# A change to a kernel

A Trainium2 kernel in Tile. Each change is traced through the code before it is run; then its result is given, and at the end why.

## The inputs

From the reference program:

~~~python
D_MODEL = 1024
BATCH = 1
SEQ = 512
DEPTH = 1
EPS = 1e-6
NEG_INF = -1e30
FORCE_SCORE = 1e4
N_BRANCH = 3
GMLP_WIDTH = 1024
GMLP_GROUPS = 4
GMLP_GROUP_DIM = GMLP_WIDTH // GMLP_GROUPS
GMLP_CHUNK = 128
NSA_HEADS = 16
NSA_KV_GROUPS = 4
NSA_HEAD_DIM = 64
NSA_HPG = NSA_HEADS // NSA_KV_GROUPS
NSA_Q_WIDTH = NSA_HEADS * NSA_HEAD_DIM
NSA_KV_WIDTH = NSA_KV_GROUPS * NSA_HEAD_DIM
CMP_BLOCK = 32
CMP_STRIDE = 16
CMP_HIDDEN = 256
SEL_BLOCK = 64
SEL_TOP_N = 16
WINDOW = 512
NSA_Q_CHUNK = 64
RNN_WIDTH = 1024
RNN_HEADS = 16
RNN_HEAD_DIM = RNN_WIDTH // RNN_HEADS
CONV_WIDTH = 4
LRU_C = 8.0
D_FF = -(-8 * D_MODEL // (3 * 256)) * 256
IN_SPLITS = (GMLP_WIDTH, GMLP_WIDTH, NSA_Q_WIDTH, 6 * NSA_KV_WIDTH, N_BRANCH * NSA_HEADS, RNN_WIDTH, RNN_WIDTH, N_BRANCH * D_MODEL)
D_IN = sum(IN_SPLITS)
kernel_name = "hybrid_gmlp_nsa_rglru_block"
~~~

The reference program's inputs, by name, type and shape:

~~~text
x: float32 [1, 512, 1024]
g_pre_mix: float32 [1, 1024]
g_post_mix: float32 [1, 1024]
g_pre_ffn: float32 [1, 1024]
g_post_ffn: float32 [1, 1024]
w_in: float32 [1, 1024, 9776]
gmlp_ln_g: float32 [1, 1024]
gmlp_ln_b: float32 [1, 1024]
gmlp_ws: float32 [1, 4, 128, 128]
gmlp_bs: float32 [1, 4, 128]
nsa_pe_k: float32 [1, 32, 64]
nsa_pe_v: float32 [1, 32, 64]
nsa_wk1: float32 [1, 2048, 256]
nsa_wk2: float32 [1, 256, 64]
nsa_wv1: float32 [1, 2048, 256]
nsa_wv2: float32 [1, 256, 64]
rnn_conv_w: float32 [1, 4, 1024]
rnn_conv_b: float32 [1, 1024]
rnn_wa: float32 [1, 16, 64, 64]
rnn_ba: float32 [1, 1024]
rnn_wx: float32 [1, 16, 64, 64]
rnn_bx: float32 [1, 1024]
rnn_lam: float32 [1, 1024]
w_br_a: float32 [1, 1024, 1024]
w_br_b: float32 [1, 1024, 1024]
w_br_c: float32 [1, 1024, 1024]
w_o: float32 [1, 1024, 1024]
w_ffn_in: float32 [1, 1024, 5632]
w_ffn_out: float32 [1, 2816, 1024]
~~~

## The kernel

This version passes the check below. Parts that the changes do not touch are left out, as marked.

~~~python
from contextlib import ExitStack
import concourse.bass as bass
import concourse.tile as tile
from concourse import mybir
from concourse._compat import with_exitstack
import concourse._compat as _compat
def _quiet(msg, *args, **kwargs):
    pass
_compat.warn_once_per_call_stack = _quiet
_compat.log.warn_once_per_call_stack = _quiet
try:
    import concourse.bass as _b
    _b.log.warn_once_per_call_stack = _quiet
except Exception:
    pass
F32 = mybir.dt.float32
F32R = mybir.dt.float32r
I32 = mybir.dt.int32
AF = mybir.ActivationFunctionType
OP = mybir.AluOpType
PSUM = bass.MemoryType.PSUM
S = 512
D = 1024
NK = 8
G = 4
NCMP = 31
NFF = 22
EPS = 1e-6
GELU_K = 0.044715
GELU_C = 0.7978845608028654
V_PRE, V_POST, V_PREF, V_POSTF, V_LNG, V_LNB = 0, 8, 16, 24, 32, 40
V_CW, V_CB, V_BA, V_BX, V_LAM = 48, 80, 88, 96, 104
NVEC = 112
T_XR, T_U, T_CMP, T_QKV, T_MG = 0, 16, 24, 28, 40
OUT_SHAPE = (S, D)
@with_exitstack
def hybrid_block(ctx: ExitStack, tc: tile.TileContext, A, out):
    nc = tc.nc
    V, SC, GP, PE, SY = nc.vector, nc.scalar, nc.gpsimd, nc.tensor, nc.sync
    const = ctx.enter_context(tc.tile_pool(name="const", bufs=1))
    mid = ctx.enter_context(tc.tile_pool(name="mid", bufs=1))
    stage = ctx.enter_context(tc.tile_pool(name="stage", bufs=2))
    merge = ctx.enter_context(tc.tile_pool(name="merge", bufs=1))
    wts = ctx.enter_context(tc.tile_pool(name="wts", bufs=2))
    big = ctx.enter_context(tc.tile_pool(name="big", bufs=1))
    phase = [None]
    TAGS = {"h": 4, "y": 4, "m": 2}
    PHASES = ({"slab": 3, "wab": 2, "vt": 2, "xc": 1, "tg": 2}, {"q": 2, "k": 1, "v": 1, "P": 2, "yb": 2, "mask": 1, "q32": 2, "tg": 1, "pc": 1},
              {"mo": 4, "x": 2, "gb": 1, "f": 1, "fx": 1})
    BANKS = [{"mm": 6, "tr": 2}, {"mm": 2, "sc": 2, "tr": 3, "o": 1}, {"mm": 6, "tr": 2}]
    psum = [None, None, None]
    def next_banks(i):
        if psum[0]:
            psum[0].__exit__(None, None, None)
        psum[0] = tc.tile_pool(name=f"psum{i}", bufs=1, space=PSUM, reuse_waits="tile")
        psum[1:] = psum[0].__enter__(), BANKS[i]
    def next_phase(i):
        if phase[0]:
            phase[0].__exit__(None, None, None)
        phase_pool.clear()
        phase[0] = tc.tile_pool(name=f"phase{i}", bufs=1, reuse_waits="tile")
        pool = phase[0].__enter__()
        for t in PHASES[i]:
            phase_pool[t] = (pool, PHASES[i][t])
    phase_pool = {}
    cnt = [0]
    def nm(s):
        cnt[0] += 1
        return f"{s}_{cnt[0]}"
    def slab(name, dt=F32, tag="slab", shape=(4, S)):
        pool, bufs = (merge if tag == "m" else big, TAGS[tag]) if tag in TAGS else phase_pool[tag]
        return pool.tile([128, *shape], dt, tag=tag, name=nm(name), bufs=bufs)
    def row(name, dt=F32, tag="row"):
        pool, bufs = phase_pool[tag] if tag in phase_pool else (mid, 6)
        return pool.tile([128, S], dt, tag=tag, name=nm(name), bufs=bufs)
    def bank(tag):
        return psum[1].tile([128, S], F32, tag=tag, name=nm(tag), bufs=psum[2][tag])
    class Pair:
        def __init__(self, name, dt=F32, tag="slab"):
            self.t = [slab(name, dt, tag) for _ in range(2)]
        def __getitem__(self, k):
            return self.t[k // 4][:, k % 4, :]
    def f32(ap):
        return ap.bitcast(F32)
    def split(src, hi, lo, lo_eng=None):
        res["hi"] = SC.activation(hi, src, AF.Copy)
        e = lo_eng or V
        if e is GP:
            GP.tensor_sub(lo, src, f32(hi))
        else:
            res["lo"] = V.tensor_sub(lo, src, f32(hi))
    res = {}
    wlist = []
    def w_in(*tiles):
        wlist.extend((A["w_in"][t], None) for t in tiles)
    def w_branch(i, j0=0, j1=8):
        for j in range(j0, j1):
            w_in(T_MG + 8 * i + j)
            wlist.append((A["w_br"][i, j], None))
    wlist += [(A["w_v"][i], None) for i in range(8)]
    w_in(T_CMP, *range(0, 8, 2), *range(1, 8, 2), *range(8, 16, 2), *range(9, 16, 2), T_CMP + 1)
    wlist.append((A["w_gate"], "gate"))
    w_in(T_CMP + 2, T_CMP + 3)
    w_in(T_MG + 16, T_MG + 17)
    for j in range(8):
        wlist.append((A["w_br"][2, j], None))
        if j < 6:
            w_in(T_MG + 18 + j)
    w_in(*range(T_U, T_U + 8), *range(T_QKV, T_QKV + 3))
    wlist += [(A["w_vp"][0, i], None) for i in range(2)]
    FILL = (3, 2, 3, 8)
    fill = []
    for j in range(8):
        fill += [(A["w_in"][T_MG + j], None), (A["w_br"][0, j], None)]
    for g in range(G):
        wlist += fill[:FILL[g]]
        fill = fill[FILL[g]:]
        if g < G - 1:
            w_in(*range(T_QKV + 3 * g + 3, T_QKV + 3 * g + 6))
        if g == 1:
            wlist += [(A["w_vp"][1, i], None) for i in range(2)]
    w_branch(1)
    wlist += [(A["w_o"][k], t) for k, t in enumerate(["h"] * 4 + ["f"] + ["m"] * 2 + [None])]
    HEAD, LAST, LASTV = 2, 2, 2
    WAIT, STEP = (5, 6, 7), (1, 1, 2)
    wlist += [(A["w_fi"][i], None if i < 2 else "h") for i in range(2 * HEAD)]
    wstop = [len(wlist)]
    NS = 9
    NP = NFF // 2 - NS
    wlist += [(A["w_fo"][i], "y" if i < 2 else None) for i in range(NP)]
    wfirst_half = len(wlist)
    wlist += [(A["w_fo"][NFF // 2 + i], "y" if NP - LAST <= i < NP - 2 else None) for i in range(NP)]
    wready = {}
    wnext = [0]
    wfirst = []
    def wload(upto):
        while wnext[0] < min(upto, wstop[0]):
            i = wnext[0]
            ap, tag = wlist[i]
            raw = stage.tile([128, 1024], F32, tag="raw", name=nm("raw"), bufs=2)
            parts = [slice(0, 512), slice(512, 1024)] if i == 0 else [slice(0, 1024)]
            for n, p in enumerate(parts):
                res["ld"] = (SC if i == n == 0 else SY).dma_start(raw[:, p], ap[:, p])
                if i == 0:
                    x_in(n + 1)
            if tag == "gate":
                hi = lo = wts.tile([128, 1024], F32R, tag="hi", name=nm("hi"), bufs=3)
                SC.activation(hi, raw, AF.Copy)
                r, h = (t.rearrange("p (k m) -> p k m", m=128)[:, :, 64:] for t in (raw, hi))
                V.tensor_sub(h, r, f32(h))
                wready[i] = (hi, lo)
                wnext[0] += 1
                continue
            if tag:
                u = slab("u", F32R, tag, (2, 1024))
                hi, lo = u[:, 0], u[:, 1]
            else:
                hi = wts.tile([128, 1024], F32R, tag="hi", name=nm("hi"), bufs=3)
                lo = wts.tile([128, 1024], F32R, tag="lo", name=nm("lo"), bufs=3)
            todo = [(raw[:, p], hi[:, p], lo[:, p], V) for p in parts]
            if i == 0:
                wfirst.extend(todo)
            else:
                split(*todo[0])
            wready[i] = (hi, lo)
            wnext[0] += 1
    wcur = [0]
    def unit():
        i = wcur[0]
        wcur[0] += 1
        wload(i + 3)
        return wready.pop(i)
    def passes(ps, hi, lo, xh, xl, m=128, n0=0, n1=S):
        t = 0
        for k in range(NK):
            for w, x in ((hi, xh), (hi, xl), (lo, xh)):
                res["mm"] = PE.matmul(ps[:m, n0:n1], w[:, k * 128:k * 128 + m], x[k][:, n0:n1], start=(t == 0),
                          stop=(t == 3 * NK - 1))
                t += 1
                if t % 6 == 0 and t < 3 * NK:
                    yield
    def half_passes(ps, hi, lo, i):
        t = 0
        n = slice(256 * i, 256 * i + 256)
        for k in range(NK):
            x = res["A"][i, k // 4]
            for w, l in ((hi, 0), (hi, 1), (lo, 0)):
                res["mm"] = PE.matmul(ps[:, n], w[:, k * 128:k * 128 + 128], x[:, l, k % 4, :], start=(t == 0),
                                      stop=(t == 3 * NK - 1))
                t += 1
                if t % 6 == 0 and t < 3 * NK:
                    yield
    def matrix(ps, xh, xl, m=128):
        hi, lo = unit()
        yield from passes(ps, hi, lo, xh, xl, m)
    next_phase(0)
    next_banks(0)
    def const0(shape, name):
        return phase_pool["slab"][0].tile(shape, F32, name=name, bufs=1)
    xt = Pair("xt", tag="m")
    def x_in(k):
        SY.dma_start(xt[k], A["xT"][:, k, :])
    x_in(0)
    vec = const0([128, NVEC], "vec")
    SY.dma_start(vec, A["vec"])
    wload(1)
    ones = const0([128, 128], "ones")
    V.memset(ones, 1.0)
    warm = const.tile([128, 1], F32, name="warm")
    V.memset(warm, 0.0)
    SC.activation(warm, warm, AF.Exp)
    ident = const.tile([128, 128], F32, name="ident")
    GP.memset(ident, 0.0)
    GP.affine_select(ident, ident, pattern=[[-1, 128]], compare_op=OP.not_equal, fill=1.0,
                     base=0, channel_multiplier=1)
    cmask = const.tile([128, 4, 32], F32, name="cmask")
    GP.memset(cmask, 0.0)
    GP.affine_select(cmask, cmask, pattern=[[128, 4], [-16, 32]], compare_op=OP.is_ge,
                     fill=-1e30, base=-31, channel_multiplier=1)
    V.memset(cmask[:, :, 31:32], -1e30)
    seen = const.tile([128, 1], F32, name="seen")
    GP.memset(seen, 1.0)
    GP.affine_select(seen, seen, pattern=[[0, 1]], compare_op=OP.is_ge, fill=0.0, base=-31,
                     channel_multiplier=1)
    eps = const.tile([128, 1], F32, name="eps")
    V.memset(eps, EPS)
    def rsqrt(dst, src, n, scale, eps):
        a = const.tile([128, 8], F32, tag="rs_a", name=nm("rs_a"), bufs=2)[:, :n]
        ib = const.tile([128, 8], I32, tag="rs_i", name=nm("rs_i"), bufs=2)[:, :n]
        t = const.tile([128, 8], F32, tag="rs_t", name=nm("rs_t"), bufs=2)[:, :n]
        V.tensor_scalar(a, src, scale, eps, op0=OP.mult, op1=OP.add)
        V.tensor_scalar(ib, a.bitcast(I32), 1, None, op0=OP.logical_shift_right)
        V.tensor_scalar(dst.bitcast(I32), ib, -1.0, float(0x5F3759DF), op0=OP.mult, op1=OP.add)
        for _ in range(3):
            V.tensor_mul(t, dst, dst)
            V.scalar_tensor_tensor(t, t, -0.5, a, op0=OP.mult, op1=OP.mult)
            V.scalar_tensor_tensor(dst, t, 1.5, dst, op0=OP.add, op1=OP.mult)
    def spread(ps, col):
        for c in range(4):
            PE.matmul(ps[:, c * 128:(c + 1) * 128], col[:, c:c + 1].to_broadcast([128, 128]), ident,
                      start=True, stop=True)
    pw = bank("mm")
    for _ in range(11):
# ... lines 244 to 246 left out
    def scaled(k):
        g = vec[:, V_PRE + k:V_PRE + k + 1]
        SC.activation(gh[k], xt[k], AF.Copy, scale=g)
        V.scalar_tensor_tensor(gl[k], xt[k], g, f32(gh[k]), op0=OP.mult, op1=OP.subtract)
# ... lines 251 to 266 left out
    ssx = const.tile([128, 4], F32, name="ssx")
    rstd = const.tile([128, 4], F32, name="rstd")
    rmul = const.tile([128, 3, 4], F32, name="rmul")
# ... lines 270 to 329 left out
    def gelu2(x, dst, c=None):
        s = row("gs")
        SC.activation(s, x, AF.Square, scale=GELU_K ** 0.5 if c is None else rmul[:, 0, c:c + 1])
        V.scalar_tensor_tensor(s, s, 1.0, x, op0=OP.add, op1=OP.mult)
        SC.activation(s, s, AF.Tanh, scale=GELU_C if c is None else rmul[:, 1, c:c + 1])
        V.scalar_tensor_tensor(dst, s, 1.0, x, op0=OP.add, op1=OP.mult)
    wab = {}
    def load_wab():
        raw = slab("wabr", shape=(NK, 2, 128))
# ... lines 339 to 353 left out
    def xr_tile(b, c):
# ... lines 355 to 360 left out
        def cw(w):
            return vec[:, V_CW + 8 * w + k:V_CW + 8 * w + k + 1]
# ... lines 363 to 366 left out
        X = [row("x0", F32R), row("x1", F32R)]
# ... lines 368 to 407 left out
    def rec_scan(b):
        r = rec[b]
        for c in range(4):
            k = 4 * b + c
            a, t, ti = (r[n][:, c, :] for n in ("R", "T", "TI"))
            V.scalar_tensor_tensor(t, a, 1.0, t, op0=OP.add, op1=OP.mult)
            V.tensor_mul(t, t, ti)
            yield
            V.tensor_tensor_scan(ti, a, t, 0.0, op0=OP.mult, op1=OP.add)
            yield
    def rg_tile(b, c):
        ps = bank("mm")
        yield from matrix(ps, hh, hl)
        gelu2(ps, rec[b]["GG"][:, c, :])
        rec[b]["gelu"] = c + 1
    def rec_out(b):
        yc["h", b], yc["l", b] = slab("ych", F32R, "y"), slab("ycl", F32R, "y")
        for c in range(4):
            while rec[b].get("gelu", 0) <= c:
                yield
            y = row("yc32")
            V.tensor_mul(y, rec[b]["TI"][:, c, :], rec[b]["GG"][:, c, :])
            split(y, yc["h", b][:, c, :], yc["l", b][:, c, :])
            yield
# ... lines 432 to 446 left out
    def v_half(f):
# ... lines 448 to 450 left out
        def product(c, i, kk, t, hi, lo):
            k = 2 * i + kk
            x, w = ((gh, hi), (gl, hi), (gh, lo))[t]
            res["mm"] = PE.matmul(b[c], x[k][:, c * 128:(c + 1) * 128], w[:, kk * 512:kk * 512 + 512],
                                  start=(k == 0 and t == 0), stop=(k == NK - 1 and t == 2))
        for i in range(4 - LASTV):
            hi, lo = unit()
            if f == 0:
# ... lines 459 to 464 left out
            for c in range(4):
# ... lines 466 to 468 left out
                yield
        us = [unit() for _ in range(LASTV)]
        for c in range(4):
            for i in range(LASTV):
                for kk in range(2):
                    for t in range(3):
                        product(c, 4 - LASTV + i, kk, t, *us[i])
                yield
            gelu2(b[c], gm["v"][c // 2][:, c % 2, f * 512:f * 512 + 512], c)
    def v_norm():
        st = const0([128, 4, 2, 6], "bnst")
        ag = const.tile([128, 4, 2], F32, name="bnag")
        sd = const.tile([128, 2, 4], F32, name="bnsd")
# ... lines 482 to 491 left out
        for c in range(4):
            v = gm["v"][c // 2][:, c % 2, :]
            V.tensor_scalar(v, v, sd[:, 0, c:c + 1], sd[:, 1, c:c + 1], op0=OP.mult, op1=OP.add)
            yield
    sums = tc.dram_tile([NS, 2, 128, 2, 512], F32, name="sums")
    def sums_prep(first):
        r = {}
        for _ in range(first):
            yield
        for s in range(NS + 1):
            if s:
                x = r[s - 1]
                with tc.issue_after(res["lo"].ins):
                    V.tensor_sub(x[:, 1, 0], x[:, 1, 1], x[:, 1, 0])
                V.tensor_add(x[:, 0, 0], x[:, 0, 0], x[:, 1, 0])
                V.tensor_tensor(x[:, :, 1], x[:, :, 1], x[:, 0:1, 0].to_broadcast([128, 2, 512]), op=OP.subtract)
                for i in range(2):
                    SY.dma_start(sums[s - 1, i], x[:, :, i])
            if s < NS:
                x = r[s] = slab("fo", shape=(2, 2, 512))
                for n in range(2):
                    with tc.issue_after(res["ld"].ins):
                        SY.dma_start(x[:, n].rearrange("p a n -> p (a n)"), A["w_fo"][n * (NFF // 2) + NFF // 2 - NS + s])
            yield
            yield
    ya = {}
    def u_tile(j):
# ... lines 519 to 530 left out
        cb = mid.tile([128, 1, 128], F32, tag="cb", name=nm("cb"), bufs=2)
# ... lines 532 to 541 left out
    gates = const.tile([128, 4, 64], F32, name="gates")
    kcb = const.tile([128, G, 64], F32, name="kcb")
    vch = const.tile([128, S], F32R, name="vch")
    vcl = const.tile([128, S], F32R, name="vcl")
# ... lines 546 to 566 left out
    def cmp_tile(i):
# ... lines 568 to 571 left out
        X = comp[kv][:, :, :, 1:33]
# ... lines 573 to 585 left out
    def compress(kv):
# ... lines 587 to 593 left out
        X = comp[kv]
# ... lines 595 to 611 left out
        pb = mid.tile([128, 2, 1], F32, tag="pb", name=nm("pb"), bufs=2)
# ... lines 613 to 651 left out
    at = {}
# ... lines 653 to 656 left out
    def behind(gen):
        for i, _ in enumerate(gen):
            if i == 2 and pending:
                pending.pop(0)()
            yield
    def q_tile(g, p):
        if p == 0:
            at[g] = dict(q=slab("q", F32R, "q"), q32=[None, None])
        Q = at[g]["q"]
# ... lines 666 to 676 left out
    def k_tile(g):
        K = slab("K", F32R, "k", (2, 2, S))
        at[g]["k"] = K
        ps = bank("mm")
        yield from behind(matrix(ps, hh, hl))
        for br in range(2):
            own, other = slice(64 * br, 64 * br + 64), slice(64 - 64 * br, 128 - 64 * br)
            SC.activation(K[own, 0, br, :], ps[own], AF.Copy)
            V.tensor_sub(K[own, 1, br, :], ps[own], f32(K[own, 0, br, :]))
            SY.dma_start(f32(K[other, :, br, :]), f32(K[own, :, br, :]))
        yield
    def v_pair(n):
        us = [unit() for _ in range(2)]
        bs = [bank("mm") for _ in range(2)]
        for c in range(4):
# ... lines 692 to 700 left out
            if c == 1:
                while n == 1 and 1 not in done:
                    yield
                VV = slab("V", F32R, "v", (4, 2, 2, 2, 64))
# ... lines 705 to 711 left out
    def cmp_probs(g):
# ... lines 713 to 720 left out
        P = at[g]["pc"] = row("pc", tag="pc").rearrange("p (a h n) -> p a h n", a=4, h=4)
        P3 = P.rearrange("p a h n -> p (a h) n")
        st = mid.tile([128, 2, 4, 4], F32, tag="pcst", name=nm("pcst"), bufs=2)
# ... lines 724 to 737 left out
    def late(g):
        return 3 if g < G - 1 else 2
    def cmp_values(g):
        P = at[g]["pc"]
# ... lines 742 to 744 left out
        PT = [row("pct", F32R) for _ in range(2)]
# ... lines 746 to 760 left out
    class Unit:
        po = {}
        def __init__(self, g, a, brs):
            self.g, self.a, self.brs, self.n = g, a, brs, 128 * (a + 1)
            self.blocks = [(br, kt) for br in brs for kt in range(a + 1)]
            self.last = (1, a)
            self.pt = {}
        def part(self, j, br):
            o = self.brs.index(br) * self.n
            return self.T[:, j, o:o + self.n]
        def scores(self, j):
            g, a, n, brs = self.g, self.a, self.n, self.brs
            w = len(brs)
            if j == 0:
                self.T = slab("P", tag="P")
                self.st = mid.tile([128, 3, 4, w], F32, tag="ast", name=nm("ast"), bufs=3)
# ... lines 777 to 788 left out
            if j == 3:
# ... lines 790 to 796 left out
                for b, br in enumerate(brs):
                    o = b * n
                    t = self.T[:, own:4, o:o + n]
                    V.tensor_tensor(t, t, st[:, 2, own:4, b:b + 1].to_broadcast([128, 4 - own, n]), op=OP.mult)
        def turn(self, br, kt):
            pt = bank("tr")
            for j in range(4):
                PE.transpose(pt[:, j * 128:(j + 1) * 128], self.part(j, br)[:, kt * 128:(kt + 1) * 128], ident)
            ph, pl = row("ph", F32R), row("pl", F32R)
            split(pt, ph, pl)
            self.pt[br, kt] = ph, pl
# ... lines 808 to 830 left out
    def mask_in():
        mask[0] = slab("mask", tag="mask", shape=(S,))
        GP.memset(mask[0], 0.0)
        GP.affine_select(mask[0][:, 384:], mask[0][:, 384:], pattern=[[-1, 128]], compare_op=OP.is_ge,
                         fill=-1e30, base=0, channel_multiplier=1)
    def attention(fills):
        slot = [0]
        LAG_T, LAG_V, LAG_C, LAG_K = 3, 3, 2, 3
        def steps(g, slots):
            units = [Unit(g, 0, (0, 1)), Unit(g, 1, (0, 1))] + [Unit(g, a, (br,)) for a in range(2, 4) for br in range(2)]
            SQ = [(n, j) for n in range(len(units)) for j in range(4)]
            TQ = [(n, b) for n, u in enumerate(units) for b in u.blocks]
            VQ = list(TQ)
# ... lines 844 to 847 left out
            while SQ or TQ or VQ:
# ... lines 849 to 852 left out
                while room > 0:
# ... lines 854 to 857 left out
                    elif TQ and sdone.get(TQ[0][0], 1e9) + LAG_T <= t and len(TQ) + 3 > len(VQ):
                        n, b = TQ.pop(0)
                        units[n].turn(*b)
                        tslot[n, b] = t
                        if b == units[n].blocks[-1]:
# ... lines 863 to 878 left out
        def cmp_step():
            wait[0] += 1
            if wait[0] % LAG_C == 0:
                next(compressed, None)
        def chain():
            for g in range(G):
                if g:
                    yield from cmp_probs(g)
                while g not in ready:
                    yield
                yield from cmp_values(g)
                cmp_done.add(g)
# ... lines 891 to 910 left out
    def yb_split():
        yb["h"], yb["l"] = Pair("ybh", F32R, "y"), Pair("ybl", F32R, "y")
        for k in range(NK):
            split(yb["y"][k], yb["h"][k], yb["l"][k])
        yield
    mg = {}
    def gate_part(b, j):
        ps = bank("mm")
        yield from matrix(ps, hh, hl)
        if b == "b":
            if j == 0:
                mg["t"] = slab("tg", tag="fx")
            t = mg["t"][:, j % 4, :]
        else:
            t = row("tg", tag="tg")
        mg[b, j] = t
        res["tanh"] = SC.activation(t, ps, AF.Tanh, scale=0.5)
    def branch_part(b, j, y):
        ps = bank("mm")
        yield from matrix(ps, y["h"], y["l"])
        if "m" not in mg:
            mg["m"] = Pair("merged", tag="m")
        t = mg.pop((b, j))
        m = mg["m"][j]
        if b == "c":
            V.scalar_tensor_tensor(m, t, 1.0, ps, op0=OP.add, op1=OP.mult)
        else:
            V.scalar_tensor_tensor(t, t, 1.0, ps, op0=OP.add, op1=OP.mult)
            V.tensor_add(m, m, t)
            if b == "b":
                if j == 0:
                    mg["h"], mg["l"] = Pair("mh", F32R, "mo"), Pair("ml", F32R, "mo")
                split(m, mg["h"][j], mg["l"][j])
    def rows_in():
        gb = slab("gb", tag="gb", shape=(2, D))
        res["gb"] = gb
        SC.dma_start(gb[:, 0], bass.AP(tensor=A["grow"].tensor, offset=A["grow"].offset, ap=[[0, 128], [1, D]]))
        SC.dma_start(gb[:, 1], bass.AP(tensor=A["grow"].tensor, offset=A["grow"].offset + D,
                                       ap=[[0, 128], [1, D]]))
        V.tensor_scalar(gb[:, 0], gb[:, 0], -0.25, None, op0=OP.mult)
        V.tensor_scalar(gb[:, 1], gb[:, 1], -0.5, None, op0=OP.mult)
        xs = [slab("xr", tag="x", shape=(2, D)) for _ in range(2)]
        for i in range(2):
            SC.dma_start(xs[i], A["x"][:, 2 * i:2 * i + 2, :])
        res["x"] = [xs[c // 2][:, c % 2, :] for c in range(4)]
        res["ss"] = const.tile([128, 4, 4], F32, name="ss")
        res["A"] = {(i, f): slab("A", F32R, "y", (2, 4, 256)) for i in range(2) for f in range(2)}
    WO = ((0, 1), (2,), (3,))
# ... lines 959 to 976 left out
    def root2(dst, src, n):
        t = const.tile([128, 3, 2], F32, tag="r2", name=nm("r2"), bufs=2)
        a, root, u = (t[:, i, :n] for i in range(3))
        SC.activation(root, src, AF.Sqrt, scale=1.0 / D, bias=eps)
        V.tensor_scalar(a, src, 1.0 / D, EPS, op0=OP.mult, op1=OP.add)
        V.reciprocal(dst, root)
        V.tensor_mul(u, dst, dst)
        V.tensor_mul(u, u, a)
        V.scalar_tensor_tensor(dst, u, -3.0, dst, op0=OP.add, op1=OP.mult)
    def wo_norm(n):
        b, ss, gb = res["wo", n], res["ss"], res["gb"]
        cs = WO[n]
        c0, m = cs[0], len(cs)
        q = slice(c0, c0 + m)
        y = {}
        for c in cs:
            for f in range(2):
                j = row("junk")
                SC.activation(j, b[c, f], AF.Square, scale=0.5, accum_out=ss[:, f, c:c + 1])
                y[c, f] = row("yg")
                V.tensor_mul(y[c, f], b[c, f], gb[:, 0, f * 512:f * 512 + 512])
        yield 1
        V.tensor_add(ss[:, 0, q], ss[:, 0, q], ss[:, 1, q])
# ... lines 1000 to 1016 left out
        F = res["F"]
        for c in cs:
            for f in range(2):
                x = row("xn")
                fs = slice(f * 512, f * 512 + 512)
                V.scalar_tensor_tensor(x, res["x"][c][:, fs], ss[:, 3, c:c + 1], gb[:, 1, fs],
                                       op0=OP.mult, op1=OP.mult)
                pt = bank("tr")
# ... lines 1025 to 1038 left out
    def token_sums():
        F = res["F"]
        spill()
        prep.load(HEAD)
        prep.load(HEAD + 1)
        V.tensor_sub(F[2], F[0], F[2])
        yield 1
# ... lines 1046 to 1049 left out
        for n, f in (("S3", 2), ("S2", 0), ("S1", 3), ("S4", 1)):
            res[n] = slab(n, F32R, "mo", (2, 4, 256))
            split(F[f], res[n][:, 0], res[n][:, 1])
            yield 1
        for step in prep.steps(HEAD):
            step()
            yield 1
    def spill():
        d = tc.dram_tile([4, 128, D], F32, name="x1")
        res["x1"] = d
        for c in range(4):
            SY.dma_start(d[c], res["x"][c])
    def unspill(c):
        if c == 0:
            xs = [slab("xr", tag="x", shape=(2, D)) for _ in range(2)]
            res["x"] = [xs[c // 2][:, c % 2, :] for c in range(4)]
        SY.dma_start(res["x"][c], res["x1"][c])
    ff = {"t": [], "all": []}
    def ffn_tile(j):
        if j % 4 == 0:
            ff["s"] = slab("f", tag=("m", "fx", "f", "x", "x", "y")[j // 4])
            ff["all"].append(ff["s"])
        ff["t"].append(ff["s"][:, j % 4, :])
        return ff["t"][j]
# ... lines 1074 to 1087 left out
    class Prep:
        def __init__(self):
            self.raw, self.g = {}, {}
            self.own = None
        def tiles(self):
            w = [[wts.tile([128, 1024], F32R, tag=t, name=nm(t), bufs=3) for t in ("hi", "lo")] for _ in range(3)]
# ... lines 1094 to 1105 left out
        def load(self, j):
            if j >= NFF:
                return
            if (j - HEAD) % 2:
                r = slab("raw2", tag="gb", shape=(2, 1024))
                r = [r[:, 0], r[:, 1]]
            else:
                r = [stage.tile([128, 1024], F32, tag="raw", name=nm("raw"), bufs=2) for _ in range(2)]
            for i in range(2):
                SY.dma_start(r[i], A["w_fi"][2 * j + i])
            self.raw[j] = r
        def steps(self, j):
            if j >= NFF:
                return []
            if self.own is None:
                self.tiles()
            g = self.own[(j - HEAD) % 2]
            r, T = self.raw[j], self.T
            B = {"B11": r[0][:, :512], "B21": r[0][:, 512:], "B12": r[1][:, :512], "B22": r[1][:, 512:]}
            def b_pair():
                split(r[0], *g["B11", "B21"])
            def t13():
                V.tensor_sub(T[:, 0], B["B11"], B["B12"])
                V.tensor_sub(T[:, 1], B["B22"], B["B12"])
            def t24():
                V.tensor_add(T[:, 2], B["B22"], T[:, 0])
                V.tensor_sub(T[:, 3], B["B21"], T[:, 2])
            def s13():
                split(T[:, 0:2, :].rearrange("p a n -> p (a n)"), *g["T1", "T3"])
            def s22():
                split(B["B22"], *g["B22"])
            def s24():
                split(T[:, 2:4, :].rearrange("p a n -> p (a n)"), *g["T2", "T4"])
# ... lines 1139 to 1141 left out
    PRODUCTS = {"P1": ("B11", (0, 0)), "P2": ("B21", (0, 1)), "P3": ("B22", "S4"), "P4": ("T4", (1, 1)),
# ... lines 1143 to 1150 left out
            first = p in ("P1", "P7", "P2")
            if first:
                d[p] = bank("mm")[:, :256]
            ps = d[{"P6": "P1", "P5": "P1", "P3": "P1", "P4": "P7"}.get(p, p)]
            for k in range(4):
                ks = slice(k * 128, k * 128 + 128)
                for t, (w, l) in enumerate(((hi, 0), (hi, 1), (lo, 0))):
                    res["mm"] = PE.matmul(ps, w[:, ks], x[:, l, k, :], start=(first and k == t == 0),
                                          stop=(k == 3 and t == 2), skip_group_check=not first)
        def rows(j):
            d = st[j]
            x, y = row("fx"), row("fy")
            d.update(a=x[:, :256], b=x[:, 256:], d=y[:, :256], f=ffn_tile(j))
        def keep(j, n):
            SC.activation(st[j][n], st[j]["P1"], AF.Copy)
        def step(j, name):
            if j < j0 or j >= j1:
                return
            d = st.setdefault(j, {})
            if name[0] == "P":
                product(j, name)
            if name == "P1":
                rows(j)
                keep(j, "a")
            elif name == "P6":
                keep(j, "b")
            elif name == "P5":
                keep(j, "d")
            elif name == "C11":
                V.tensor_add(d["a"], d["a"], d["P2"])
                SC.activation(d["a"], d["a"], AF.Silu)
            elif name == "C22":
                V.tensor_add(d["d"], d["d"], d["P7"])
            elif name == "C12":
                V.tensor_mul(d["f"][:, :256], d["a"], d["P1"])
            elif name == "C21":
                V.tensor_add(d["b"], d["b"], d["P7"])
                res["silu"] = SC.activation(d["b"], d["b"], AF.Silu)
                V.tensor_mul(d["f"][:, 256:], d["b"], d["d"])
        for j in range(j0, j1 + 1):
            if j < j1 - 1:
                todo = prep.steps(j + 1)
                prep.load(j + 2)
            elif j == j1 - 1:
                wstop[0] = wfirst_half
                todo = [lambda: None, lambda: wload(wnext[0] + 1), lambda: down_in(0), lambda: wload(wnext[0] + 1),
                        lambda: down_in(1)]
            else:
                todo = []
            def go():
                if todo:
                    todo.pop(0)()
            if j == j1:
                for name in ("P5", "C22", "P4", "C21"):
                    if name == "P4":
                        next(tail)
                    step(j - 1, name)
                next(tail)
                step(j - 1, "P3")
                step(j - 1, "C12")
                return
            step(j, "P2")
            step(j - 1, "P5")
            step(j, "P1")
            go()
            step(j - 1, "C22")
            step(j, "C11")
            go()
            step(j, "P7")
            go()
            step(j - 1, "P3")
            step(j - 1, "C12")
            go()
            step(j, "P6")
            go()
            step(j - 1, "P4")
            step(j - 1, "C21")
            go()
    def fpair(i):
        return ff["all"][i // 2][:, i % 2 * 2:i % 2 * 2 + 2, :].rearrange("p a n -> p (a n)")
    def down_in(i):
        if i >= NP:
            return
        u = slab("fs", F32R, ("m", "gb", "h", "h", "h")[i], (2, 2, S))
        split(fpair(i), *(u[:, l].rearrange("p a n -> p (a n)") for l in range(2)))
        for n, l in enumerate("hl"):
            ff.setdefault(l, []).extend(u[:, n, k, :] for k in range(2))
    def block(ps, c, i, hi, lo, start):
        q = slice(c * 128, (c + 1) * 128)
        for kk in range(2):
            k = 2 * i + kk
            ws = slice(kk * 512, kk * 512 + 512)
            for t, (x, w) in enumerate(((ff["h"], hi), (ff["h"], lo), (ff["l"], hi))):
                PE.matmul(ps, x[k][:, q], w[:, ws], start=(start and kk == t == 0),
                          stop=(kk == 1 and t == 2), skip_group_check=True)
    def down_first():
        b = res["b0"] = [bank("mm") for _ in range(4)]
        res["gf"] = [row("gf") for _ in range(2)]
        for i in range(2):
            SC.dma_start(res["gf"][i], bass.AP(tensor=A["grow"].tensor, offset=A["grow"].offset + 2 * D + 512 * i,
                                               ap=[[0, 128], [1, 512]]))
            V.tensor_scalar(res["gf"][i], res["gf"][i], -0.5, None, op0=OP.mult)
        res["y"] = Pair("yo", tag="y")
        for i in range(NP):
            hi, lo = unit()
            down_in(i + 2)
            for c in (range(4) if i < NP - 1 else (2, 3, 0, 1)):
                block(b[c], c, i, hi, lo, i == 0)
                yield
    class Seven:
        def __init__(self):
            self.keep = [slab("kS", tag="h", shape=(8, 256)) for _ in range(2)]
            self.w, self.x = {}, {}
            self.turn = 0
        def raw(self):
            tag = (None, "m", "y", "y")[self.turn % 4]
            self.turn += 1
            if tag:
                r = slab("raw3", tag=tag, shape=(2, 1024))
                return r[:, 0], r[:, 1]
            return [stage.tile([128, 1024], F32, tag="raw", name=nm("raw"), bufs=2) for _ in range(2)]
        def stream(self):
            return [wts.tile([128, 1024], F32R, tag=t, name=nm(t), bufs=3) for t in ("hi", "lo")]
        def prep_a(self, s):
            i = NP + s
            r0, r1 = self.raw()
            SY.dma_start(r0, A["w_fo"][i])
            SY.dma_start(r1.rearrange("p (a n) -> p a n", a=2), sums[s, 0])
            yield
            w1 = self.stream()
            split(r0, *w1)
            yield
            w2 = slab("w2", F32R, "mo", (2, 1024))
            w2 = w2[:, 0], w2[:, 1]
            split(r1, *w2)
            yield
            F, k = fpair(i), self.keep[s // 8][:, s % 8]
            V.tensor_sub(F[:, 256:512], F[:, :256], F[:, 256:512])
            V.tensor_sub(k, F[:, 768:], F[:, 256:512])
            yield
            u = slab("ua", F32R, "mo", (2, 1024))
            split(F[:, :768], u[:, 0, :768], u[:, 1, :768])
            split(k, u[:, 0, 768:], u[:, 1, 768:])
            for p, x, w, o in (("P1", 0, w1, 0), ("P7", 256, w2, 512), ("P2", 512, w1, 512), ("P6", 768, w2, 0)):
                self.x[s, p] = [u[:, l, x:x + 256] for l in range(2)]
                self.w[s, p] = [t[:, o:o + 512] for t in w]
            yield
        def prep_b(self, s):
            i = NP + s
            r0, r1 = self.raw()
            SY.dma_start(r0[:, 512:], A["w_fo"][NFF // 2 + i, :, 512:])
            SY.dma_start(r1.rearrange("p (a n) -> p a n", a=2), sums[s, 1])
            yield
            w1 = [t[:, :512] for t in self.stream()]
            split(r0[:, 512:], *w1)
            yield
            w2 = slab("w3", F32R, "mo", (2, 1024))
            w2 = w2[:, 0], w2[:, 1]
            split(r1, *w2)
            yield
            F, k = fpair(i), self.keep[s // 8][:, s % 8]
            V.tensor_add(F[:, 256:512], k, F[:, :256])
            V.tensor_sub(F[:, 512:768], F[:, 512:768], k)
            yield
            u = slab("ub", F32R, "mo", (2, 1024))
            split(F[:, 256:], u[:, 0, :768], u[:, 1, :768])
            for p, x, w, o in (("P5", 0, w2, 512), ("P3", 256, w1, 0), ("P4", 512, w2, 0)):
                self.x[s, p] = [u[:, l, x:x + 256] for l in range(2)]
                self.w[s, p] = [t[:, o:o + 512] for t in w]
            yield
        def product(self, s, p, ps, start):
            (xh, xl), (hi, lo) = self.x[s, p], self.w[s, p]
            for c in range(2):
                q = slice(c * 128, c * 128 + 128)
                for t, (x, w) in enumerate(((xh, hi), (xh, lo), (xl, hi))):
                    res["mm"] = PE.matmul(ps[c], x[:, q], w, start=(start and t == 0), stop=(t == 2),
                                          skip_group_check=True)
    def close_first(c, ps, add):
        ss = res["ss"]
        y = res["y"].t[0][:, c, :]
        V.tensor_add(y, ps, add)
        j = row("junk")
        SC.activation(j, y, AF.Square, accum_out=ss[:, 0, c:c + 1])
        V.tensor_mul(y, y, res["gf"][0])
        V.tensor_scalar(ss[:, 3, c:c + 1], ss[:, 0, c:c + 1], 1.0 / D, EPS, op0=OP.mult, op1=OP.add)
    def sweeps(sv):
        b = res["b0"]
        zu = slab("zu", tag="h")
        z, u3 = [zu[:, n, :] for n in range(2)], [zu[:, n + 2, :] for n in range(2)]
        for n in range(2):
            SC.activation(z[n], b[2 + n], AF.Copy)
        X2, X1, X3 = b[:2], [bank("mm") for _ in range(2)], [bank("tr") for _ in range(2)]
        X4 = [bank("mm") for _ in range(2)]
        steps = iter(())
        def go(n=9):
            for _ in range(n):
                next(steps, None)
        for s in range(NS):
            end = s >= NS - 2
            for p, X in (("P1", X1), ("P6", X3), ("P7", X4)) + (() if end else (("P2", X2),)):
                sv.product(s, p, X, s == 0 and p != "P2")
                go(2)
            go()
            if not end:
                steps = sv.prep_a(s + 2)
        for s in (NS - 2, NS - 1):
            sv.product(s, "P2", X2, False)
            steps = sv.prep_b(s - NS + 2)
            if s == NS - 2:
                p1, u2 = [[row("p1") for _ in range(2)] for _ in range(2)]
                for n in range(2):
                    SC.activation(p1[n], X1[n], AF.Copy)
                for n in range(2):
                    V.tensor_add(X3[n], X3[n], p1[n])
                for n in range(2):
                    SC.activation(u2[n], X3[n], AF.Copy)
                for n in range(2):
                    V.tensor_add(X4[n], X4[n], u2[n])
                for n in range(2):
                    SC.activation(u3[n], X4[n], AF.Copy)
            go()
        for n in range(2):
            close_first(n, X2[n], p1[n])
        X5 = [bank("mm") for _ in range(2)]
        for s in range(NS):
            for p, X in (("P5", X5), ("P3", X3), ("P4", X4)):
                sv.product(s, p, X, s == 0 and p == "P5")
                go(2)
                if s == NS - 1 and p == "P5":
                    p5 = [row("p5") for _ in range(2)]
                    for n in range(2):
                        SC.activation(p5[n], X5[n], AF.Copy)
                    for n in range(2):
                        V.tensor_add(X5[n], X5[n], u3[n])
                if s == NS - 1 and p == "P3":
                    for n in range(2):
                        V.tensor_add(X3[n], X3[n], p5[n])
            go()
            if s + 2 < NS:
                steps = sv.prep_b(s + 2)
            elif s + 2 == NS:
                wstop[0] = len(wlist)
        for n in range(2):
            close_first(2 + n, X4[n], z[n])
        res["b1"] = X3 + X5
    def down_last():
        b = res["b1"]
        def close(c):
            ss = res["ss"]
            y = res["y"].t[1][:, c, :]
            j = row("junk")
            SC.activation(j, b[c], AF.Square, accum_out=ss[:, 1, c:c + 1])
            V.tensor_mul(y, b[c], res["gf"][1])
            t = const.tile([128, 3], F32, tag="cl", name=nm("cl"), bufs=2)
            root, a, u = (t[:, i:i + 1] for i in range(3))
            r = ss[:, 2, c:c + 1]
            SC.activation(root, ss[:, 1, c:c + 1], AF.Sqrt, scale=1.0 / D, bias=ss[:, 3, c:c + 1])
            V.tensor_scalar(a, ss[:, 1, c:c + 1], 1.0 / D, ss[:, 3, c:c + 1], op0=OP.mult, op1=OP.add)
            V.reciprocal(r, root)
            V.scalar_tensor_tensor(u, r, a, r, op0=OP.mult, op1=OP.mult)
            V.scalar_tensor_tensor(r, u, -3.0, r, op0=OP.add, op1=OP.mult)
            cut = [(1, 0, 512), (0, 0, 512)] if c < 3 else [(1, 0, 512), (0, 0, 256), (0, 256, 512)]
            for n, (i, lo, hi) in enumerate(cut):
                y = res["y"].t[i][:, c, lo:hi]
                fs = slice(i * 512 + lo, i * 512 + hi)
                V.scalar_tensor_tensor(y, y, r, res["x"][c][:, fs], op0=OP.mult, op1=OP.add)
                (SC if n == 1 else SY).dma_start(out[c * 128:(c + 1) * 128, fs], y)
        for c in range(4):
            unspill(c)
        for i in range(NP - LAST):
            hi, lo = unit()
            for c in (2, 3, 0, 1):
                block(b[c], c, i, hi, lo, False)
                yield
        us = [unit() for _ in range(LAST)]
        for c in range(4):
            for i in range(LAST):
                block(b[c], c, NP - LAST + i, *us[i], False)
                yield
            close(c)
    def run(main, side=None, rate=1.0, keep=False):
        credit = 0.0
        late = []
        for m in main:
            for w in m:
                for x in late:
                    x[0] -= 1
                if late and late[0][0] <= 0:
                    if next(late[0][1], 0) == 0:
                        late.pop(0)
                if w:
                    late.append([w, m])
                    break
                credit += rate
                while side is not None and credit >= 1.0:
                    credit -= 1.0
                    if next(side, 0) == 0:
                        side = None
            credit += rate
        for _, m in late:
            for _ in m:
                pass
        if side is not None and not keep:
            for _ in side:
                pass
    def seq(*gens):
        for g in gens:
            for _ in g:
                yield 1
    def both(*gens):
        gens = list(gens)
        while gens:
            for g in list(gens):
                if next(g, 0) == 0:
                    gens.remove(g)
                else:
                    yield 1
    def rnn(b):
        return [t(b, c) for t in (xr_tile, rg_tile) for c in range(4)]
    def qkv(g):
        return [q_tile(g, 0), q_tile(g, 1), k_tile(g)] + ([v_pair(g // 2)] if g % 2 == 0 else [])
    def branch(b, y, j0=0, j1=8):
        r = []
        for j in range(j0, j1):
            r += [gate_part(b, j), branch_part(b, j, y)]
        return r
    run([v_half(0), v_half(1), cmp_tile(0)], seq(norm(), load_wab()))
    side = seq(softplus(), rec_batch(0), rec_batch(1), rec_scan(0), rec_out(0), rec_scan(1), rec_out(1))
    run(rnn(0) + rnn(1) + [cmp_tile(1), gate_tile(), cmp_tile(2), cmp_tile(3)], side, 0.3, True)
    run([compress(0), gate_part("c", 0), gate_part("c", 1)], side)
    yc["h"], yc["l"] = ([yc[n, k // 4][:, k % 4, :] for k in range(NK)] for n in "hl")
    ahead = [x for j in range(8) for x in [branch_part("c", j, yc)] + ([gate_part("c", j + 2)] if j < 6 else [])]
    prep_fo = sums_prep(1)
    def then(gen):
        yield from gen
        next(prep_fo, None)
    run([then(x) for x in ahead], seq(compress(1), gmlp_prep(), v_norm()))
    run([then(u_tile(j)) for j in range(8)])
    next_phase(1)
    next_banks(1)
    for tag in ("sc", "sc", "o"):
        bank(tag)
    mask_in()
    run(qkv(0))
    run([], seq(cmp_probs(0)))
    fill = [("a", x) for x in branch("a", ya)]
    fills = []
    for g in range(G):
        fills.append(fill[:FILL[g]])
        fill = fill[FILL[g]:]
        if g < G - 1:
            fills[g] += list(zip("qqkv", qkv(g + 1)))
    attention(fills)
    run([], yb_split())
    next_phase(2)
    next_banks(2)
    rows_in()
    run(branch("b", yb))
    with tc.issue_after(res["tanh"].ins):
        SC.activation(warm, warm, AF.Sqrt)
    run([wo_pass(0)])
    first, second = wo_norm(0), wo_norm(1)
    run([wo_pass(1)], first, 1.0, True)
    run([wo_pass(2)], both(first, second), 2.0)
    run([ffn_head(HEAD)], seq(wo_norm(2), token_sums()))
    first = down_first()
    ffn_fast(HEAD, NFF, first)
    with tc.issue_after(res["silu"].ins):
        SC.activation(warm, warm, AF.Sqrt)
    sv = Seven()
    run([first], seq(sv.prep_a(0), sv.prep_a(1)), 1.0)
    sweeps(sv)
    run([down_last()])
    phase[0].__exit__(None, None, None)
    psum[0].__exit__(None, None, None)
def _tiles(w):
    k, n = w.shape
    return w.reshape(k // 128, 128, n // 128, 128).transpose(2, 1, 0, 3)
def _cols(v):
    return v.reshape(-1, 128).T
def _layout(inp):
    import numpy as np
    f = {k: np.asarray(v) for k, v in inp.items()}
    f = {k: (v if k == "x" else v[0]) for k, v in f.items()}
    x = f["x"][0]
    a = {}
    a["x"] = x.reshape(4, 128, D).transpose(1, 0, 2)
    a["xT"] = x.T.reshape(NK, 128, S).transpose(1, 0, 2)
    a["vec"] = np.concatenate(
        [_cols(f[n]) for n in ("g_pre_mix", "g_post_mix", "g_pre_ffn", "g_post_ffn",
                               "gmlp_ln_g", "gmlp_ln_b")]
        + [_cols(f["rnn_conv_w"][w]) for w in range(4)]
        + [_cols(f[n]) for n in ("rnn_conv_b", "rnn_ba", "rnn_bx", "rnn_lam")], axis=1)
    w = f["w_in"]
    u, v, q, kv, ng, xr, rg, mgate = np.split(w, np.cumsum([1024, 1024, 1024, 1536, 48, 1024, 1024]), axis=1)
    kc, vc, ks, vs, kw, vw = np.split(kv, 6, axis=1)
    parts = []
    for c in range(8):
        parts += [xr[:, 128 * c:128 * c + 128], rg[:, 128 * c:128 * c + 128]]
    parts += [u, kc, vc]
    for g in range(G):
        s = slice(64 * g, 64 * g + 64)
        parts += [q[:, 256 * g:256 * g + 256], ks[:, s], kw[:, s]]
    parts.append(mgate)
    a["w_in"] = _tiles(np.concatenate(parts, axis=1)).reshape(-1, 128, 1024)
    vp = np.stack([vs.reshape(D, G, 64), vw.reshape(D, G, 64)], axis=2)
    a["w_vp"] = vp.reshape(2, 4, 128, 2, 256).transpose(3, 0, 2, 1, 4).reshape(2, 2, 128, 1024)
    a["w_v"] = v.reshape(4, 2, 128, 2, 512).transpose(3, 0, 2, 1, 4).reshape(8, 128, 1024)
    gate = np.zeros((D, 128), w.dtype)
    gate[:, :48] = gate[:, 64:112] = ng
    a["w_gate"] = _tiles(gate).reshape(128, 1024)
    a["w_br"] = np.stack([_tiles(f[n]) for n in ("w_br_a", "w_br_b", "w_br_c")]).reshape(3, 8, 128, 1024)
    a["w_o"] = f["w_o"].reshape(NK, 128, D)
    fi = _tiles(f["w_ffn_in"])
    a["w_fi"] = np.stack([fi[:NFF], fi[NFF:]], axis=1).reshape(2 * NFF, 128, 1024)
    a["w_fo"] = f["w_ffn_out"].reshape(11, 2, 128, 2, 512).transpose(3, 0, 2, 1, 4).reshape(22, 128, 1024)
    a["grow"] = np.stack([f[n] for n in ("g_post_mix", "g_pre_ffn", "g_post_ffn")])
    wab = np.zeros((128, 2, NK, 128), w.dtype)
    for i, n in enumerate(("rnn_wa", "rnn_wx")):
        for h in range(16):
            o = 64 * (h % 2)
            wab[o:o + 64, i, h // 2, o:o + 64] = f[n][h]
    a["wab"] = wab
    a["wsT"] = f["gmlp_ws"].transpose(2, 0, 1)
    a["bs"] = np.broadcast_to(f["gmlp_bs"][None], (128, G, 128))
    a["cw1"] = np.stack([f[n].reshape(16, 128, 256).transpose(1, 0, 2) for n in ("nsa_wk1", "nsa_wv1")])
    a["cw2"] = np.stack([f[n].reshape(2, 128, 64).transpose(1, 0, 2) for n in ("nsa_wk2", "nsa_wv2")])
    pes = []
    for n in ("nsa_pe_k", "nsa_pe_v"):
        pt = f[n].T
        pes.append(np.concatenate([pt, np.roll(pt, -1, axis=1)], axis=0))
    a["cpe"] = np.stack(pes)
    return {k: np.ascontiguousarray(v) for k, v in a.items()}
def kernel(**inputs):
    import numpy as _np
    import concourse.bacc as _bacc
    from concourse.bass_utils import run_bass_kernel_spmd as _run
    arrays = _layout(inputs)
    nc = _bacc.Bacc("TRN2", target_bir_lowering=False, num_devices=1)
    feed, aps = {}, {}
    for name, a in arrays.items():
        feed[f"in_{name}"] = a
        aps[name] = nc.dram_tensor(f"in_{name}", a.shape, mybir.dt.from_np(a.dtype), kind="ExternalInput").ap()
    out = nc.dram_tensor("out", (S, D), F32, kind="ExternalOutput").ap()
    with tile.TileContext(nc) as tc:
        hybrid_block(tc, aps, out)
    r = _run(nc, [feed], core_ids=[0])
    return r.results[0]["out"][None]
~~~

## The check

Each version is built for the chip and then run in the instruction-level simulator with its race detector on. The run must end, and the outputs must be finite and agree with the reference within bounds. A version can fail by a data race, a semaphore race, a deadlock, NaN or inf, wrong values, a read of memory that it has not written, or a refusal by the build. The simulator fills memory that was never written with NaN and refuses most reads of bytes that still belong to an earlier tile. Tile gives a tile its slot at its first write; tiles of one tag take their slots in the order in which the code first writes them, while other ready work may be reordered; a deadlock over slots is found when the kernel is built.

## Change 1, to the kernel above

~~~diff
--- before.py
+++ after.py
@@ -121,11 +121,11 @@
             wlist += [(A["w_vp"][1, i], None) for i in range(2)]
     w_branch(1)
     wlist += [(A["w_o"][k], t) for k, t in enumerate(["h"] * 4 + ["f"] + ["m"] * 2 + [None])]
-    HEAD, LAST, LASTV = 2, 2, 2
+    HEAD, LAST, LASTV = 2, 1, 2
     WAIT, STEP = (5, 6, 7), (1, 1, 2)
     wlist += [(A["w_fi"][i], None if i < 2 else "h") for i in range(2 * HEAD)]
     wstop = [len(wlist)]
-    NS = 9
+    NS = 10
     NP = NFF // 2 - NS
     wlist += [(A["w_fo"][i], "y" if i < 2 else None) for i in range(NP)]
     wfirst_half = len(wlist)
~~~

### Trace

1. The diff, hunk by hunk.
 - `LAST` 2 → 1: the number of units gathered in `down_last`, and the "y" range of the second-half list.
 - `NS` 9 → 10: `sums` in DRAM, `sums_prep` trips, `Seven` steps, and through `NP = NFF // 2 - NS` the value NP 2 → 1. This reaches tags "y", "m", "gb", "h", "mo" and the weight list.

2. Weight list. The first half becomes one entry, `w_fo[0]`, tag "y". The second half is `w_fo[11]`, whose condition `0 <= 0 < -1` is false, so its tag is None. In `ffn_fast` the second `wload(wnext[0] + 1)` stops at `wstop[0] = wfirst_half`, and `down_in(1)` returns by `if i >= NP`. `down_first` takes one unit, and `down_last` takes `range(0)` and then one. Two entries, two takes: the count agrees.

3. Does `sums_prep` still finish in phase 0? `ahead` has 8 + 6 = 14 generators and `u_tile` gives 8, so there are 22 calls of `next(prep_fo, None)`. The first call stops at the `first` yield, and the body of s runs at call 2 + 2s. For s = 10 that is call 22, the last one, and it stores `sums[9]`. The rows are 1 + s and 12 + s, at most 10 and 21. This closes exactly.

4. Does `next(tail)` run dry? `down_first` now yields 4 times (c = 2, 3, 0, 1), each block with start True in its own bank. The printed tail takes two, and `run([first], ...)` takes the rest. Some lines of `ffn_fast` are left out; the printed ones close.

5. Indices in `Seven`: i = 1 + s runs to 10, and `fpair(10)` is `ff["all"][5]`, first half. `self.keep[s // 8][:, s % 8]` reaches keep[1][1]. The `sweeps` turns with `end = s >= 8` and P2 for s = 8, 9 match. Nothing is out of bounds.

6. Lifetime of the "m" slots, `TAGS` "m": 2. The feed-forward slab `ff["all"][0]` takes tag "m" (j // 4 == 0), and `down_in(0)` makes `fs` with tag "m". Both slots are thus taken after the last mixer tiles. When do they go free?
 - `fs`: `block` reads `ff["h"]` and `ff["l"]`, k = 0, 1, in `down_first` and again in `down_last`, on banks `res["b1"]`, which the sweeps finish first.
 - `ff["all"][0]`: it holds tiles 0..3, that is `fpair(0)` and `fpair(1)`. With NP = 2 both pairs were read by `down_in`, so this slab ended before `Seven`. With NP = 1, `fpair(1)` is the F of `Seven` step s = 0. It is read by `prep_a(0)` and again by `prep_b(0)`: `split(F[:, 256:], u[:, 0, :768], u[:, 1, :768])`.

7. The next "m" tile: `raw` uses `(None, "m", "y", "y")[self.turn % 4]`. Turn 0 is `prep_a(0)`; turn 1 is `prep_a(1)`, tag "m". Its first write is `SY.dma_start(r0, A["w_fo"][i])`. It needs one of the two slots of step 6.

8. Can `prep_b(0)` be reordered ahead and free the slab? Its `V.tensor_add` and `V.tensor_sub` on F need no new slot. Its last reader writes `ub`, tag "mo", and tiles of one tag are first written in code order. Before `ub` stands the "mo" tile `w2` of `prep_a(1)`, written by `split(r1, *w2)`, where r1 is the second half of the turn-1 tile. That half is loaded only once the tile has its slot. So the cycle is: turn-1 raw waits for `ff["all"][0]`, which waits for `ub`, which waits for `w2` of s = 1, which waits for the turn-1 raw.

9. Can the other slot break it? `fs` ends in `down_last`, whose blocks add to X3 and X5 after every P3 and P5 product, those of s = 1 included. They need `self.w[1, ...]`, and `prep_b(1)` in turn needs the F left by `prep_a(1)`. That way is closed too.

10. "gb" loses its `fs`, and "y" loses one weight tile; both losses lighten the load. Block arithmetic over K still covers pairs 0..10 once each.

11. Ranking: the slot cycle on "m" holds on every schedule and is met while the kernel is built. No fault in values or bounds was found ahead of it. The forecast is a deadlock over slots.

Verdict before the run: it deadlocks (chance of passing: 4 in 100).

### Result

The version deadlocked.

~~~text
DeadlockException: Deadlock detected!
Tile xr_1478_10259 (needed by I-10261, InstDMACopy from kernel.py::1066) is waiting for a slot of tag 'x' of pool 'phase2' (bufs=2); all of that tag's slots are held by f_1282_8288, f_1309_8747.
Tile raw3_1360_9479 (needed by I-9480, InstDMACopy from kernel.py::1277) is waiting for a slot of tag 'm' of pool 'merge' (bufs=2); all of that tag's slots are held by f_1207_7078, fs_1343_9336.
Tile raw_1403_9782 (needed by I-9784, InstDMACopy from kernel.py::1277) is waiting for a slot of tag 'raw' of pool 'stage' (bufs=2); all of that tag's slots are held by raw_1382_9617, raw_1383_9618.
Tile raw3_1398_9741 (needed by I-9742, InstDMACopy from kernel.py::1277) is waiting for a slot of tag 'y' of pool 'big' (bufs=4); all of that tag's slots are held by f_1334_9202, raw3_1372_9535, raw3_1377_9576, raw3_1393_9700.
If the tiles on a line above must be live at the same time, raise bufs= for their tag or give some of them another tag.
  line 1595, in kernel: with tile.TileContext(nc) as tc:
~~~

## Trying a fix

Steps 6 to 9 found it: `raw3_1360_9479` waits for tag "m", held by `f_1207_7078` (`fpair(1)`, needed by `prep_b(0)`) and `fs_1343_9336`. The other lines queue behind it. With NP at 1, `down_in(1)` leaves "gb" empty, so the lasting `fs` can live there.

~~~diff
--- before.py
+++ after.py
@@ -1232,5 +1232,5 @@
         if i >= NP:
             return
-        u = slab("fs", F32R, ("m", "gb", "h", "h", "h")[i], (2, 2, S))
+        u = slab("fs", F32R, ("gb", "m", "h", "h", "h")[i], (2, 2, S))
         split(fpair(i), *(u[:, l].rearrange("p a n -> p (a n)") for l in range(2)))
         for n, l in enumerate("hl"):
~~~

One "m" slot then rotates among the raw tiles while `ff["all"][0]` keeps the other until `prep_b(0)`. The last "gb" load is tile 21, used up during j = 20, before `down_in(0)` at j = 21; no later tile needs "gb". Both shapes hold 2048 elements, so no space is added. The risk is a left-out step still reading that load, or a hidden wait on "y" or "mo", whose order appears unchanged. Chance of passing: 88 in 100.

The patched version passed the check.

The pass confirms that freeing one "m" slot from the lasting `fs` ends the deadlock; the patched version was not run on a chip. The patch cures the fault and keeps `LAST` = 1 and `NS` = 10. `fs` now waits for the last readers of the tile 21 load. That these finish during j = 20 rested partly on left-out lines.

## Why change 1 failed

The case turns on the rule, given with the check, that tiles of one tag are first written in code order: the "mo" tile `ub` of `prep_b(0)` cannot come before the `w2` of `prep_a(1)`. Before the change NP was 2, so step 0 used `fpair(2)`, in `ff["all"][1]` (tag "fx"), and `down_in(1)` was the last use of `fpair(1)`. No reader of the first "m" slab waited on `Seven`.

On a chip. The build stops while the instructions are being ordered, so no program exists and nothing reaches a chip.

The trace in hindsight. The forecast was right, and steps 6 to 8 decided it. Step 9 names a link that does not close its way: the subtractions on F in `prep_a(1)` do not read the waiting raw tile. The order of tag "mo" does close it, since `w3` and `ub` of `prep_b(1)` come after `w2` of `prep_a(1)`. The result settles the doubt of step 9, whether the other slot could break the cycle, and the patched version passes once that slot is free.

The counts hold: 14 + 8 = 22 calls, the s = 10 body at call 2 + 20 = 22; two list entries against two takes; `fpair(10)` in `ff["all"][5]`, 10 // 2 = 5; `self.keep[1][:, 1]` at s = 9. Step 4 rested partly on left-out lines of `ffn_fast`. The patched version leaves all of these as they were and passes.

To carry over. When a constant moves the boundary between two phases that share slabs, recompute which slab each index falls in, and check that its last reader does not wait, directly or through the code order of another tag, on a tile that can get a slot only when that slab gives up its own.
